# A change to a kernel

A Trainium2 kernel in raw Bass. Each change is traced through the code before it is run; then its result is given, and at the end why.

## The inputs

From the reference program:

~~~python
D_MODEL = 1024
BATCH = 1
SEQ = 256
DEPTH = 1
DEC_BATCH = 1
DEC_SEQ = 1024
PAST_LEN = 128
HEAD_DIM = 64
MIX_WIDTH = D_MODEL
ATTN_WIDTH = MIX_WIDTH // 2
GMLP_WIDTH = MIX_WIDTH - ATTN_WIDTH
N_ATTN_HEADS = ATTN_WIDTH // HEAD_DIM
N_GMLP_GROUPS = GMLP_WIDTH // HEAD_DIM
IN_PROJ_WIDTH = 3 * ATTN_WIDTH + 2 * GMLP_WIDTH
GMLP_CHUNK = 128
DILATED_BRANCHES = ((128, 1), (512, 4), (2048, 16))
ATTN_BLOCK = 64
N_REL_BUCKETS = 32
REL_MAX_DISTANCE = 1024
N_EXPERTS = 16
EC_CAPACITY_FACTOR = 2
D_FF_EXPERT = 2816
DEEPNORM_ALPHA = (2 * DEPTH) ** 0.25
DEEPNORM_BETA = (8 * DEPTH) ** -0.25
LN_EPS = 1e-5
kernel_name = 'hybrid_dilated_attn_gmlp_ec_moe_encoder'
_drawn_inputs = setup_inputs
def setup_inputs(seed: int = 0) -> dict:
    key = jax.random.key(seed)
    ks = jax.random.split(key, 20)
    f32 = jnp.float32
    nrm = lambda k, shape, s: jax.random.normal(k, shape, f32) * s
    return {
        'x_prompt': nrm(ks[0], (BATCH, SEQ, D_MODEL), 1.0),
        'x_sample': nrm(ks[1], (DEC_BATCH, DEC_SEQ, D_MODEL), 1.0),
        'rel_bias_table': nrm(ks[2], (N_REL_BUCKETS, N_ATTN_HEADS), 0.5),
        'w_in': nrm(ks[3], (DEPTH, D_MODEL, IN_PROJ_WIDTH), D_MODEL ** -0.5),
        'b_in': nrm(ks[4], (DEPTH, IN_PROJ_WIDTH), 0.02),
        'gmlp_ln_g': 1.0 + nrm(ks[5], (DEPTH, GMLP_WIDTH), 0.02),
        'gmlp_ln_b': nrm(ks[6], (DEPTH, GMLP_WIDTH), 0.02),
        'gmlp_w_s': nrm(ks[7], (DEPTH, N_GMLP_GROUPS, GMLP_CHUNK, GMLP_CHUNK), GMLP_CHUNK ** -0.5),
        'gmlp_b_s': 1.0 + nrm(ks[8], (DEPTH, N_GMLP_GROUPS, GMLP_CHUNK), 0.02),
        'w_out': nrm(ks[9], (DEPTH, MIX_WIDTH, D_MODEL), MIX_WIDTH ** -0.5 * DEEPNORM_BETA),
        'ln1_g': 1.0 + nrm(ks[10], (DEPTH, D_MODEL), 0.02),
        'ln1_b': nrm(ks[11], (DEPTH, D_MODEL), 0.02),
        'w_router': nrm(ks[12], (DEPTH, D_MODEL, N_EXPERTS), D_MODEL ** -0.5),
        'w_gate': nrm(ks[13], (DEPTH, N_EXPERTS, D_MODEL, D_FF_EXPERT), D_MODEL ** -0.5),
        'w_up': nrm(ks[14], (DEPTH, N_EXPERTS, D_MODEL, D_FF_EXPERT), D_MODEL ** -0.5),
        'w_down': nrm(ks[15], (DEPTH, N_EXPERTS, D_FF_EXPERT, D_MODEL), D_FF_EXPERT ** -0.5 * DEEPNORM_BETA),
        'ln2_g': 1.0 + nrm(ks[16], (DEPTH, D_MODEL), 0.02),
        'ln2_b': nrm(ks[17], (DEPTH, D_MODEL), 0.02),
    }
def setup_inputs(seed=0):
    import zlib
    import numpy as np
    out = dict(_drawn_inputs(seed))
    spreads = {}
    factors = {'b_in': 4.726,
     'gmlp_ln_g': 28.297,
     'gmlp_ln_b': 29.089,
     'gmlp_b_s': 32.613,
     'ln1_b': 2.676,
     'ln2_g': 8.137,
     'ln2_b': 8.21,
     'rel_bias_table': 5.874,
     'ln1_g': 2.688}
    for name, (base, spread) in spreads.items():
        noise = np.random.default_rng([zlib.crc32(name.encode()), seed]).standard_normal(out[name].shape)
        drawn = base * np.exp(spread * noise) if base else spread * noise
        out[name] = __import__('jax').numpy.asarray(drawn.astype(out[name].dtype))
    for name, factor in factors.items():
        out[name] = (out[name] * factor).astype(out[name].dtype)
    return out
~~~

## The kernel

This version passes the check below. Parts that the changes do not touch are left out, as marked.

~~~python
import math
from contextlib import ExitStack
import numpy as np
import concourse.bass as bass
from concourse import mybir
F32 = mybir.dt.float32
F32R = mybir.dt.float32r
U32 = mybir.dt.uint32
ALU = mybir.AluOpType
ACT = mybir.ActivationFunctionType
AX_X = mybir.AxisListType.X
P = 128
D = 1024
KT = D // P
L_PROMPT, L_SAMPLE = 256, 1024
TOKENS = L_PROMPT + L_SAMPLE
TILES = TOKENS // P
PT = L_PROMPT // P
HEADS, HD = 8, 64
AW = HEADS * HD
E_IN = 5 * AW
EXPERTS, FF = 16, 2816
FT = FF // P
CAP_P, CAP_S = 2 * L_PROMPT // EXPERTS, 2 * L_SAMPLE // EXPERTS
# ... lines 25 to 27 left out
N_BUCKETS, MAX_DIST = 32, 1024
REL = 2 * L_SAMPLE
# ... lines 30 to 32 left out
CHUNKS = [(c, min(CHUNK, FF - c)) for c in range(0, FF, CHUNK)]
NC = len(CHUNKS)
# ... lines 35 to 40 left out
QUARTER = 256
# ... lines 42 to 58 left out
def relative_rows():
# ... lines 60 to 67 left out
    rows = np.zeros((N_BUCKETS + 1, REL), np.float32)
    rows[bucket, np.arange(REL)] = 1.0
    rows[N_BUCKETS] = np.where(count > 0, np.log(np.maximum(count, 1)), MASKED)
    return rows
def build(nc, a, outs):
# ... lines 73 to 80 left out
    with ExitStack() as ctx:
        def sem(name):
            return ctx.enter_context(nc.semaphore(name))
        psum = ctx.enter_context(nc.psum_tensor("banks", [P, 8, 512], F32))
        HI, LO = 0, 1
        def place(name, start, *shape, dt=F32):
            with ExitStack() as alone:
                if start:
                    alone.enter_context(nc.sbuf_tensor(name + "_below", [P, start], F32))
                return alone.enter_context(nc.sbuf_tensor(name, [P, *shape], dt))[(slice(None),) * (1 + len(shape))]
# ... lines 91 to 110 left out
        def q_tile(et):
            return qT_first[:, et, :] if et < 3 else qT_last[:, 0, :]
        relT = [place(f"relT{i}", at, BIAS_W) for i, at in enumerate((30720, 4352))]
        scored = place("scored", 6272, 2, L_SAMPLE)
        probs = [place(f"probs{i}", at, L_SAMPLE) for i, at in enumerate((8320, 9344, 10368, 11392))]
        probsT = [place(f"probsT{i}", at, KT, P) for i, at in enumerate((12416, 13440, 14464, 15488))]
        q_parts = [place(f"q_parts{i}", at, TOKENS, dt=F32R) for i, at in enumerate((0, 16512))]
# ... lines 118 to 123 stand in the diff
        ln1_g, ln1_b = ln1[:, 0, :], ln1[:, 1, :]
        wr = place("w_router", 27648, KT, 32)
        lpart = place("logit_parts", 27904, P)
        addup = place("sum_of_four", 28032, EXPERTS)
        x_again = place("x_again", 16384, 2, D)
        wout_front = place("wout_parts_front", 0, 8, D, dt=F32R)
        wout_back = place("wout_parts_back", 37888, 8, D, dt=F32R)
        catT = place("catT_parts", 28672, 2, 2, KT, P, dt=F32R)
# ... lines 132 to 134 left out
        x1T = place("x1T", 14336, 2, KT, P)
        aff_a = place("aff_rows", 18432, L_SAMPLE // 2)
        aff_b = place("aff_rows_next", 16384, L_SAMPLE // 2)
# ... lines 138 to 171 left out
        ident = place("ident", 52480, P)
# ... lines 173 to 182 left out
        den = place("den", 52784, 8)
        rden = place("rden", 52800, 4)
# ... lines 185 to 191 left out
        s_job = sem("job_done")
        s_free = {"act": sem("freed_by_act"), "dve": sem("freed_by_dve")}
        s_rel_out, s_relT = sem("rel_stored"), [sem(f"relT_in{i}") for i in range(2)]
        s_gelu = sem("gelu_done")
        s_stat, s_rstd, s_vn = sem("stats_done"), sem("rstd_ready"), sem("vn_ready")
        s_pool = sem("pool_chain")
# ... lines 198 to 205 stand in the diff
        s_kq, s_rest = sem("qk_high"), sem("qk_rest")
        s_dup = [[sem(f"parts_in{i}{j}") for j in range(2)] for i in range(2)]
        s_zero = sem("zero_rows")
        s_catTc, s_mix = sem("catT_copied"), sem("mix_done")
        s_res = sem("resid_done")
        s_x1, s_ax1, s_x1st = sem("x1_ready"), sem("ax1_ready"), [sem(f"x1_stored{i}") for i in range(2)]
# ... lines 212 to 238 left out
        CH = [(0, 512), (512, 512), (1024, 256)]
# ... lines 240 to 255 left out
        for n, (_, _, eng) in enumerate(jobs):
            freed.append(1 + sum(e == eng for _, _, e in jobs[:n]))
# ... lines 258 to 262 left out
        PAIRS = L_SAMPLE // P // 2
        ROUNDS = HEADS * PAIRS
        PER_HEAD = 2 * PAIRS + 1
        SHORT_ROUND = 1
        S_TILE = PT
        def tile_no(R, i):
            h, r = divmod(R, PAIRS)
# ... lines 270 to 275 stand in the diff
            h, r = divmod(R, PAIRS)
            return (PAIRS + 1) * h + r + 1 + (r >= SHORT_ROUND)
        def short_scores_done(h):
            return (PAIRS + 1) * h + SHORT_ROUND + 1
        pair_uses = []
        for R in range(ROUNDS + 2):
            if R < ROUNDS:
                pair_uses += [("scores", tile_no(R, 0)), ("scores", tile_no(R, 1))]
            if short_scored_in(R - 2):
                pair_uses += [("turned", short_no((R - 2) // PAIRS))]
            if 1 <= R <= ROUNDS:
                pair_uses += [("turned", tile_no(R - 1, 0)), ("turned", tile_no(R - 1, 1))]
        bank_pair = {use: 2 * (n % 3) for n, use in enumerate(pair_uses)}
        used_before = {use: pair_uses[n - 3] for n, use in enumerate(pair_uses) if n >= 3}
        value_groups = []
        for R in range(ROUNDS):
            if R == ROUNDS - 2:
                value_groups.append((short_no(HEADS - 1),))
            value_groups.append((tile_no(R, 0), tile_no(R, 1)))
            if short_scored_in(R - 1) and R < ROUNDS - 2:
                value_groups.append((short_no((R - 1) // PAIRS),))
        group_of = {n: g for g, tiles in enumerate(value_groups) for n in tiles}
        taken_out = [2 * g for g in range(len(value_groups))]
        def value_bank(R):
            return 7 if R == ROUNDS - 1 else 6
        PIECES = [(0, L_PROMPT), (L_PROMPT, L_SAMPLE)]
        OF_PIECE = [slice(L_SAMPLE, TOKENS), slice(0, L_SAMPLE)]
        def parts_col(token):
            return (token - L_PROMPT) % TOKENS
# ... lines 305 to 312 left out
        HIGH_STEPS = [(what, piece) for piece in (1, 0) for what in ("k", "q")]
        HIGH_AT = {0: (0,), 1: (1,), 2: (2, 3)}
        REST_STEPS = [(what, c) for what in ("k", "q") for c in range(L_PROMPT, TOKENS, L_PROMPT)] + \
# ... lines 316 to 336 left out
        def unit_src(e, u):
            if u < GU_UNITS:
                c, ks, kind = chunk_of(u)
                c0, n = CHUNKS[c]
# ... lines 341 to 347 left out
        def _(sp):
# ... lines 349 to 358 left out
            sp.dma_start(gln_g, a["gmlp_ln_g"][0:1, :].to_broadcast([P, AW])).then_inc(s_const, 16)
            sp.dma_start(gln_b, a["gmlp_ln_b"][0:1, :].to_broadcast([P, AW])).then_inc(s_const, 16)
# ... lines 361 to 363 left out
            sp.dma_start(v_bias, a["b_in"][0:1, 2 * AW:3 * AW].to_broadcast([P, AW])).then_inc(s_const, 16)
# ... lines 365 to 368 left out
            for i in range(2):
                for e in range(AW // P):
                    sp.dma_start(bsT[HD * i:HD * i + HD, e, :],
                                 a["gmlp_b_s"][0, 2 * e + i:2 * e + i + 1, :].to_broadcast([HD, P])).then_inc(s_bs, 16)
            load_win(2)
            sp.wait_ge(s_free["dve"], freed[rel_jobs[-1]])
            sp.dma_start(rel_d[:, :], rel_bias[0:HEADS, :]).then_inc(s_rel_out, 16)
            for n in range(3, len(WUNITS)):
                load_win(n)
            def load_relT(h):
                if h >= 2:
                    sp.wait_ge(s_scored, PER_HEAD * (h - 1))
# ... lines 381 to 387 left out
            for i, name in enumerate(("ln1_g", "ln1_b")):
                sp.dma_start(ln1[:, i, :], a[name][0:1, :].to_broadcast([P, D])).then_inc(s_ln1, 16)
# ... lines 390 to 395 left out
            def copy_parts(h, piece):
# ... lines 397 to 400 left out
                sp.dma_start(k_high[slot][there, cols].bitcast(F32), k_high[slot][here, cols].bitcast(F32)).then_inc(done, 16)
                if piece == 1:
                    sp.wait_ge(s_kq, len(HIGH_STEPS) * (h - 1) + HIGH_STEPS.index(("q", piece)) + 1)
                    sp.dma_start(by_tiles(q_again[slot][there, :].bitcast(F32)),
                                 by_tiles(q_parts[slot][here, cols].bitcast(F32))[:, again_tiles(h), :]).then_inc(done, 16)
                sp.wait_ge(s_rest, len(REST_STEPS) * (h - 1) + REST_OF_PIECE[piece]["k"])
                for half in (here, there)[0:1 + piece]:
                    sp.dma_start(k_low[slot][half, cols].bitcast(F32), kT[here, h // 2, tokens]).then_inc(done, 16)
                sp.wait_ge(s_rest, len(REST_STEPS) * (h - 1) + REST_OF_PIECE[piece]["q"])
                sp.dma_start(q_parts[slot][there, cols].bitcast(F32), q_tile(h // 2)[here, tokens]).then_inc(done, 16)
# ... lines 411 to 421 left out
            for piece in range(2):
                sp.wait_ge(s_dup[1][piece], PARTS_IN[piece] * (HEADS // 2))
            sp.dma_start(wout[:, 6:8, :], w_rows[:, 6:8, :]).then_inc(s_wout, 16)
            sp.dma_start(wout[:, 0:4, :], w_rows[:, 0:4, :]).then_inc(s_wout, 16)
            sp.wait_ge(s_pv, len(value_groups))
            load_x(0)
            load_x(1)
            for t in range(TILES):
# ... lines 430 to 432 left out
                rows = slice(tile_at(t) * P, (tile_at(t) + 1) * P)
                sp.dma_start(x1_d[rows, :], x1[:, t % 2]).then_inc(s_x1st[t % 2], 16)
                sp.wait_ge(s_ax1, t + 1)
                sp.dma_start(acc_d[rows, :], ax1[:, t % 2]).then_inc(s_x1st[t % 2], 16)
# ... lines 437 to 448 left out
            for i, name in enumerate(("ln2_g", "ln2_b")):
                sp.dma_start(ln2[:, i, :], a[name][0:1, :].to_broadcast([P, D])).then_inc(s_ln2, 16)
# ... lines 451 to 456 left out
        def _(pe):
# ... lines 458 to 460 left out
            def job(name):
                n = jn[0]
                assert jobs[n][0] == name
                if n >= 8:
                    eng, c = jobs[n - 8][2], freed[n - 8]
                    if c > waited[eng]:
                        pe.wait_ge(s_free[eng], c)
                        waited[eng] = c
# ... lines 469 to 474 left out
            def turn_x(t):
                pe.wait_ge(s_x[t], 16)
                for i in range(2):
                    bank, _ = job("xT")
# ... lines 479 to 481 left out
            def rows_unit(name, w, t):
                bank, _ = job(name)
# ... lines 484 to 497 left out
            for i in range(4):
                bank, _ = job("rel")
# ... lines 500 to 502 left out
            for i in range(2):
                bank, _ = job("ws")
# ... lines 505 to 507 left out
            for u, (name, half, _) in enumerate(WUNITS):
                if u == 0:
                    continue
                if (name, half) == ("v", 0):
                    pe.wait_ge(s_free["act"], freed[rel_jobs[-1] + 2])
                    for t in range(TILES):
                        bank, _ = job("gm")
# ... lines 515 to 521 left out
                if name in ("q", "k", "gu"):
                    for _ in range(6):
                        bank, (et, c) = job(name)
                        j, (c0, cn) = et % 2, CH[c]
                        for k in range(KT):
                            last = three_parts(bank[:, 0:cn], lambda p: w[:, p, k, j * P:(j + 1) * P],
                                               lambda p: x_parts[:, p, k, c0:c0 + cn], k == 0, k == KT - 1)
                        last.then_inc(s_job, 1)
                else:
                    for t in range(TILES):
                        rows_unit(name, w, t)
            freed_in_all = {eng: sum(e == eng for _, _, e in jobs) for eng in ("act", "dve")}
            pe.wait_ge(s_free["act"], freed_in_all["act"] - 2)
            pe.wait_ge(s_free["dve"], freed_in_all["dve"])
# ... lines 536 to 542 stand in the diff
                    pe.wait_ge(s_sh[piece], 3 + piece)
                    pe.wait_ge(s_sl[piece], 2 + piece)
                else:
                    pe.wait_ge(s_dup[h % 2][piece], PARTS_IN[piece] * ((h + 1) // 2))
            def scores(R):
                h, r = divmod(R, PAIRS)
                if r == 0:
                    parts_ready(h, 1)
                first = [0, 0]
                for i in range(2):
                    first[i] = pair_free(("scores", tile_no(R, i)))
                    q0 = (2 * r + i) * P
                    for c in range(2):
                        nc.tensor.matmul(psum[:, first[i] + c, :], q_parts[h % 2][:, q0:q0 + P],
                                         k_high[h % 2][:, c * 512:c * 512 + 512], start=True, stop=False)
                if r == SHORT_ROUND:
                    parts_ready(h, 0)
                    if h < 2:
                        pe.wait_ge(s_zero, h + 1)
                    if h:
                        pe.wait_ge(s_scored, short_no(h - 1) + 1)
                    for j in range(PT):
                        q0 = parts_col(j * P)
                        out, q = psum[:, 7, j * L_PROMPT:(j + 1) * L_PROMPT], q_parts[h % 2][:, q0:q0 + P]
                        nc.tensor.matmul(out, q, k_high[h % 2][:, OF_PIECE[0]], start=True, stop=False)
                        last = nc.tensor.matmul(out, q, k_low[h % 2][:, OF_PIECE[0]], start=False, stop=True)
                    last.then_inc(s_qk, 1)
                for c in range(2):
                    for i in range(2):
                        half, tile = slice(HD * i, HD * i + HD), 2 * r + i
                        q = q_parts[h % 2][half, tile * P:(tile + 1) * P] if i == h % 2 else q_again[h % 2][half, r * P:(r + 1) * P]
                        last = nc.tensor.matmul(psum[:, first[i] + c, :], q, k_low[h % 2][half, c * 512:c * 512 + 512],
# ... lines 575 to 589 stand in the diff
                else:
                    pe.wait_ge(s_scored, short_no(HEADS - 1) + 1)
                for k in range(KT):
                    for i in range(2):
                        last = nc.tensor.matmul(psum[HD * i:HD * i + HD, bank, 0:P], v_rows[:, S_TILE + k, h * HD:(h + 1) * HD],
                                                probsT[tiles[i] % 4][:, k, :], start=k == 0, stop=k == KT - 1)
# ... lines 596 to 602 stand in the diff
                    for j in range(PT):
                        last = nc.tensor.matmul(psum[HD * j:HD * j + HD, 6, P:2 * P], v_rows[:, k, h * HD:(h + 1) * HD],
                                                probsT[n % 4][:, PT * j + k, :], start=k == 0, stop=k == PT - 1)
                last.then_inc(s_pv, 1)
            for R in range(ROUNDS):
                scores(R)
# ... lines 609 to 614 stand in the diff
                if short_scored_in(R - 2):
                    turn_probs(short_no((R - 2) // PAIRS), PT * PT)
# ... lines 617 to 626 stand in the diff
                    pe.wait_ge(s_catTc, t + 1)
                    if t >= 2:
                        pe.wait_ge(s_res, t - 1)
                for n, k in enumerate(W_ORDER):
                    if t == 0 and j == 0:
                        pe.wait_ge(s_ol, n + 1)
                    if j == 0 and n == 2 and t >= 2:
                        logits(t - 2)
                    if j == 1 and n == KT // 2 and t >= 1:
                        x1_transposes(t - 1)
                    last = three_parts(psum[:, 2 + 2 * (t % 2) + j, :], lambda p: catT[:, p, t % 2, k, :],
                                       lambda p: w_out_part(p, k)[:, j * 512:(j + 1) * 512], n == 0, n == KT - 1)
                if j == 1:
                    last.then_inc(s_mix, 1)
            def x1_transposes(t):
                pe.wait_ge(s_x1, t + 1)
                if t == 0:
                    pe.wait_ge(s_att, 2 * len(value_groups))
# ... lines 645 to 662 left out
            def aff_transpose(t):
# ... lines 664 to 666 left out
                nc.tensor.transpose(psum[:, 1, 0:P], aff[:, t % 2, :], ident).then_inc(s_affT, 1)
# ... lines 668 to 683 left out
            nc.tensor.transpose(psum[:, 1, 0:80], top_idf[0:80, :], ident[0:80, 0:80]).then_inc(s_topT, 1)
# ... lines 685 to 687 left out
            nc.tensor.transpose(psum[:, 2, 0:80], id4[0:80, :], ident[0:80, 0:80]).then_inc(s_topT, 1)
# ... lines 689 to 740 left out
            def hidden_transposes(e, c):
# ... lines 742 to 747 left out
                nc.tensor.transpose(psum[0:n // 4, up_bank, 0:P], hid_p[:, c % 2, 0:n // 4], ident).then_inc(s_hT, 1)
# ... lines 749 to 796 left out
        def _(act):
            act.dma_start(rowb, a["b_in"][0:1, 4 * AW:5 * AW].to_broadcast([P, AW])).then_inc(s_rowb, 16)
            act.dma_start(table[0:N_BUCKETS, :], a["rel_bias_table"]).then_inc(s_rel_in, 16)
            def split_win(u):
# ... lines 801 to 803 left out
                nc.scalar.copy(win_parts[:, HI, u % 2], win_raw[:, u % 2]).then_inc(s_wh, 1)
            def first_high(piece):
                (c0, cn), (here, there) = PIECES[piece], halves(0)
                tokens, cols = slice(c0, c0 + cn), OF_PIECE[piece]
                nc.scalar.copy(k_high[0][here, cols], kT[here, 0, tokens]).then_inc(s_sh[piece], 1)
                nc.scalar.copy(q_parts[0][here, cols], q_tile(0)[here, tokens]).then_inc(s_sh[piece], 1)
                nc.scalar.copy(k_high[0][there, cols], kT[here, 0, tokens]).then_inc(s_sh[piece], 1)
# ... lines 811 to 815 left out
            for n, (name, arg, eng) in enumerate(jobs):
# ... lines 817 to 836 left out
                bank = psum[:, n % 8, :]
                if name == "gu":
                    et, c = arg
                    c0, cn = CH[c]
# ... lines 841 to 843 left out
                    nc.scalar.activation(gmT[:, et, c0:c0 + cn], bank[:, 0:cn], ACT.Gelu_apprx_tanh, bias=b_u[:, et:et + 1],
                                         scale=1.0).then_inc(s_free["act"], 1)
                elif name == "ws":
                    nc.scalar.copy(wsT[:, arg], bank.rearrange("p (g q) -> p g q", q=P)).then_inc(s_free["act"], 1)
                else:
                    et, c = arg
                    c0, cn = CH[c]
                    if name == "k" and arg == (0, 0):
                        nc.scalar.mul(b_qk[:, 0:4], b_qk[:, 0:4], -(HD ** -0.5)).then_inc(s_bq, 1)
# ... lines 853 to 856 left out
                    nc.scalar.activation(dst, bank[:, 0:cn], ACT.Identity, bias=b,
                                         scale=-(HD ** -0.5) if name == "q" else 1.0).then_inc(s_free["act"], 1)
# ... lines 859 to 861 left out
            def split_high(h, step):
                what, piece = HIGH_STEPS[step]
                c0, cn = PIECES[piece]
                here = halves(h)[0]
                if h >= 2 and step == 0:
                    act.wait_ge(s_qk, (PAIRS + 1) * (h - 1))
                src = (q_tile(h // 2) if what == "q" else kT[:, h // 2, :])[here, c0:c0 + cn]
                nc.scalar.copy((q_parts if what == "q" else k_high)[h % 2][here, OF_PIECE[piece]], src).then_inc(s_kq, 1)
            def probs_copy(n, blocks):
                act.wait_ge(s_pt, n + 1)
                if n >= 4:
                    act.wait_ge(s_pv, group_of[n - 4] + 1)
                b = bank_pair["turned", n]
                src = psum[:, b:b + 2, :].rearrange("p b (k c) -> p (b k) c", c=P)[:, 0:blocks, :]
                nc.scalar.copy(probsT[n % 4][:, 0:blocks, :], src).then_inc(s_ptc, 1)
            def exponent(n):
# ... lines 878 to 896 stand in the diff
                tokens = slice(tile_at(t) * P, (tile_at(t) + 1) * P)
                nc.scalar.copy(catT[:, HI, t % 2, 4:8], gmT[:, :, tokens])
                nc.scalar.copy(catT[:, HI, t % 2, 0:4], attT[:, :, tokens]).then_inc(s_ch, 1)
            def wout_high(k):
                nc.scalar.copy(w_out_part(HI, k), wout[:, k, :]).then_inc(s_oh, 1)
            act.wait_ge(s_free["act"], sum(e == "act" for _, _, e in jobs))
            act.wait_ge(s_job, len(jobs))
            first_high(0)
            for R in range(ROUNDS + 1):
# ... lines 906 to 911 stand in the diff
                    probs_copy(short_no((R - 2) // PAIRS), PT * PT)
                if R == ROUNDS - 1:
# ... lines 914 to 920 stand in the diff
                    short_exponents(R // PAIRS)
                if R // PAIRS + 1 < HEADS:
                    for step in HIGH_AT.get(R % PAIRS, ()):
                        split_high(R // PAIRS + 1, step)
                if R == ROUNDS - PAIRS:
                    act.wait_ge(s_wout_gm, 16)
                    act.wait_ge(s_qk, (PAIRS + 1) * (HEADS - 1))
# ... lines 928 to 933 stand in the diff
                if k == 2:
                    act.wait_ge(s_pv, len(value_groups))
                if k == 3:
                    act.wait_ge(s_ol, W_ORDER.index(1) + 1)
                wout_high(k)
            act.wait_ge(s_att, 2 * len(value_groups))
            for t in range(TILES + 2):
                if t >= 2:
# ... lines 942 to 945 left out
                    nc.scalar.copy(lpart, psum[:, 1, 0:P]).then_inc(s_lpc, 1)
# ... lines 947 to 949 left out
                    nc.scalar.activation(aff_e[:, m % 2], psum[:, 1, 0:EXPERTS], ACT.Exp, bias=smx[:, m % 2:m % 2 + 1], scale=1.0,
                                         accum_out=ssum[:, m % 2:m % 2 + 1]).then_inc(s_sexp, 1)
                if t + 1 < TILES:
                    cat_copy(t + 1)
                if 1 <= t <= TILES:
# ... lines 955 to 962 left out
                    nc.scalar.copy(x1T[:, m % 2], psum[:, 6:8, :].rearrange("p b (k c) -> p (b k) c", c=P)).then_inc(s_x1Tc, 1)
            def xs_copy(e):
                banks = xs_banks(e)
                for b in range(2):
                    act.wait_ge(s_xsT, 2 * e + b + 1)
                    nc.scalar.copy(xs_parts[:, HI, 4 * b:4 * b + 4, :], psum[:, banks[b], :].rearrange("p (k c) -> p k c", k=4)).then_inc(s_xsH, 1)
# ... lines 969 to 985 left out
            def hidden_high(e, c):
# ... lines 987 to 989 left out
                nc.scalar.copy(h_parts[:, HI, f0:f0 + nf, :], psum[:, gate_bank, 0:nf * P].rearrange("p (f s) -> p f s", s=P)).then_inc(s_hh, 1)
# ... lines 991 to 993 left out
                else:
                    quarters = psum[0:64, up_bank, 0:P].rearrange("p (f i s) -> p f i s", i=2, s=CAP_P)
                    nc.scalar.copy(h_short[0:64, f0:f0 + 2, :], quarters[:, :, 0, :])
                    nc.scalar.copy(h_short[64:P, f0:f0 + 2, :], quarters[:, :, 1, :]).then_inc(s_hp, 1)
# ... lines 998 to 1003 left out
            def ys_short(e):
                act.wait_ge(s_raw, e * NB + NB)
                nc.scalar.activation(ys_p, psum[:, short_bank(e, NC), 0:QUARTER], ACT.Copy, scale=gates[:, 1, e:e + 1]).then_inc(s_ys, 1)
            def normalise(i):
                act.wait_ge(s_frs, i + 1)
                nc.scalar.activation(fin[i % FIN_RING], fin[i % FIN_RING], ACT.Identity,
                                     bias=nmr[:, i:i + 1], scale=rstd[:, i:i + 1]).then_inc(s_norm, 1)
# ... lines 1011 to 1016 left out
            def unit_high(n):
# ... lines 1018 to 1020 left out
                nc.scalar.copy(w_parts[:, HI, n % SPLIT, :], raw[:, n % RING, :]).then_inc(s_hi, 1)
# ... lines 1022 to 1048 left out
        def _(dve):
            chain = [0]
            def link(ins):
                chain[0] += 1
                ins.then_inc(s_dch, 1)
                dve.wait_ge(s_dch, chain[0])
# ... lines 1055 to 1061 left out
            def gmlp_norm(t):
                dve.wait_ge(s_rstd, t + 1)
                link(nc.vector.scalar_tensor_tensor(vn[:, t, :], vn[:, t, :], mv[:, t, 0:1], gln_g, ALU.subtract, ALU.mult))
                nc.vector.scalar_tensor_tensor(vn[:, t, :], vn[:, t, :], rstd[:, t:t + 1], gln_b, ALU.mult, ALU.add).then_inc(s_vn, 1)
# ... lines 1066 to 1072 left out
            for n, (name, arg, eng) in enumerate(jobs):
# ... lines 1074 to 1079 left out
                bank = psum[:, n % 8, :]
                done = lambda ins: ins.then_inc(s_free["dve"], 1)
# ... lines 1082 to 1123 left out
            def first_low(piece):
# ... lines 1125 to 1127 left out
                low(k_low[0][here, cols], kT[here, 0, tokens], k_high[0][here, cols]).then_inc(s_sl[piece], 1)
                dve.wait_ge(s_sh[piece], 2)
                low(q_parts[0][there, cols], q_tile(0)[here, tokens], q_parts[0][here, cols]).then_inc(s_sl[piece], 1)
                if piece == 1:
                    low(k_low[0][there, cols], kT[here, 0, tokens], k_high[0][here, cols]).then_inc(s_sl[piece], 1)
            def biased(h, qt, src, n, cols, col):
                hi = qt * P + L_SAMPLE - 1
                lo = hi - (cols.stop - cols.start - 1)
                return nc.vector.tensor_tensor_reduce(out=scored[:, n % 2, cols], in0=src, in1=relT[h % 2][:, lo:hi + 1][:, ::-1], scale=1.0,
                                                      scalar=3e38, op0=ALU.add, op1=ALU.min, accum_out=nmx[:, col:col + 1])
            def add_bias(R, i):
                h, r = divmod(R, PAIRS)
                n = tile_no(R, i)
                dve.wait_ge(s_qk, scores_done(R))
                if n >= 2:
                    dve.wait_ge(s_probs, n - 1)
                if r == 0 and i == 0:
                    dve.wait_ge(s_relT[h % 2], 16 * (h // 2 + 1))
                b = bank_pair["scores", n]
                biased(h, 2 * r + i, psum[:, b:b + 2, :].rearrange("p b c -> p (b c)"), n, slice(0, L_SAMPLE), n % 4 * 2).then_inc(s_scored, 1)
            def add_short_bias(h):
                n = short_no(h)
                dve.wait_ge(s_qk, short_scores_done(h))
                dve.wait_ge(s_probs, n - 1)
                for j in range(PT):
# ... lines 1153 to 1175 stand in the diff
                low(catT[:, LO, t % 2, 4:8], gmT[:, :, tokens], catT[:, HI, t % 2, 4:8])
                low(catT[:, LO, t % 2, 0:4], attT[:, :, tokens], catT[:, HI, t % 2, 0:4]).then_inc(s_catTc, 1)
            def wout_low(k):
# ... lines 1179 to 1187 stand in the diff
            for slot in range(2):
                nc.vector.memset(k_low[slot][halves(slot)[1], OF_PIECE[0]].bitcast(F32), 0.0).then_inc(s_zero, 1)
# ... lines 1190 to 1200 stand in the diff
                    dve.wait_ge(s_pv, group_of[short_no((R - 3) // PAIRS)] + 1)
                if R >= 2:
# ... lines 1203 to 1216 stand in the diff
                dve.wait_ge(s_xa[t % 2], 16 * (t // 2 + 1))
                r = resid[:, t % 2]
                if t >= 2:
                    dve.wait_ge(s_x1, t - 1)
                link_res(nc.vector.scalar_tensor_tensor(r, x_again[:, t % 2], ALPHA, psum[:, 2 + 2 * (t % 2):4 + 2 * (t % 2), :]
                                                        .rearrange("p b c -> p (b c)"), ALU.mult, ALU.add), t)
                dve.wait_ge(s_stat, TILES + t)
                for i in range(2):
                    ins = nc.vector.bn_stats(stats[:, i, :], r[:, i * 512:(i + 1) * 512])
                link(ins)
# ... lines 1227 to 1230 left out
                link(nc.vector.scalar_tensor_tensor(r, r, mv[:, t, 0:1], ln1_g, ALU.subtract, ALU.mult))
# ... lines 1232 to 1237 left out
                nc.vector.scalar_tensor_tensor(x1[:, t % 2], r, rstd[:, t:t + 1], ln1_b, ALU.mult, ALU.add).then_inc(s_x1, 1)
            def link_res(ins, t):
                ins.then_inc(s_res, 1)
                dve.wait_ge(s_res, t + 1)
            def soft_max(t):
# ... lines 1243 to 1246 left out
                nc.vector.tensor_scalar(smx[:, t % 2:t % 2 + 1], lmx, -1.0, None, ALU.mult).then_inc(s_smx, 1)
            def soft_norm(t):
# ... lines 1249 to 1251 left out
                dve.wait_ge(s_aff, t) if t else dve.wait_ge(s_att, 2 * len(value_groups))
                link(nc.vector.reciprocal(rden[:, 0:1], ssum[:, t % 2:t % 2 + 1]))
                nc.vector.tensor_scalar(aff[:, t % 2, 0:EXPERTS], aff_e[:, t % 2], rden[:, 0:1], None, ALU.mult).then_inc(s_aff, 1)
            def aff_copy(t):
                dve.wait_ge(s_affT, t + 1)
                half, col = divmod(t, 4)
# ... lines 1258 to 1268 left out
            nc.vector.tensor_tensor(addup, addup, ident[:, 96:96 + EXPERTS], ALU.add).then_inc(s_addup, 1)
            dve.wait_ge(s_ol, KT)
# ... lines 1271 to 1332 left out
            nc.vector.tensor_scalar(out_idx[:, 0:1], psum[:, 1, EXPERTS - 1:EXPERTS], -float(L_PROMPT), None, ALU.add).then_inc(s_idx, 1)
# ... lines 1334 to 1338 left out
            def hidden(e, c):
# ... lines 1340 to 1345 left out
                nc.vector.tensor_tensor(hid[:, c % 2, 0:n], sg[:, c % 2, 0:n], up, ALU.mult).then_inc(s_mul, 1)
            def hidden_short(e, c):
# ... lines 1348 to 1351 left out
                nc.vector.tensor_tensor(hid_p[:, c % 2, 0:n4], sg_p[:, c % 2, 0:n4], psum[:, short_bank(e, c), n4:2 * n4], ALU.mult).then_inc(s_mul_p, 1)
# ... lines 1353 to 1357 left out
            def final_stats(i):
# ... lines 1359 to 1362 left out
                for j in range(2):
                    ins = nc.vector.bn_stats(fin_stats[:, j, :], t[:, j * 512:(j + 1) * 512])
# ... lines 1365 to 1393 left out
            def last_stats(rows, count, mv_t):
                for j in range(2):
                    ins = nc.vector.bn_stats(fin_stats[0:count, j, :], rows[0:count, j * 512:(j + 1) * 512])
# ... lines 1397 to 1399 left out
            def last_norm(rows, count, g, ready):
# ... lines 1401 to 1403 left out
                nc.vector.scalar_tensor_tensor(r, r, rstd[0:count, g:g + 1], ln2_b[0:count], ALU.mult, ALU.add).then_inc(s_lfin, 1)
# ... lines 1405 to 1409 left out
            for g in range(4):
                on = slice(32 * g, 32 * g + 32)
                ins = nc.vector.scalar_tensor_tensor(xs_p[0:CAP_P, g * QUARTER:(g + 1) * QUARTER], psum[on, short_bank(EXPERTS - 1, NC), 0:QUARTER],
# ... lines 1413 to 1417 left out
            for half in range(2):
                c = slice(512 * half, 512 * half + 512)
                ins = nc.vector.scalar_tensor_tensor(xs[:, c], psum[:, pair(EXPERTS - 1, NC)[half], :], gates[:, 0, EXPERTS - 1:EXPERTS], xs[:, c],
# ... lines 1421 to 1425 left out
        def _(pool):
            chain = [0]
            def link(ins):
                chain[0] += 1
                ins.then_inc(s_pool, 1)
                pool.wait_ge(s_pool, chain[0])
            nc.gpsimd.memset(ident, 0.0).then_inc(s_ident, 1)
# ... lines 1433 to 1445 left out
            def take_high_away(h, step):
                what, c0 = REST_STEPS[step]
                here, cols = halves(h)[0], slice(c0, c0 + L_PROMPT)
                pool.wait_ge(s_kq, len(HIGH_STEPS) * (h - 1) + HIGH_STEPS.index((what, int(c0 > 0))) + 1)
# ... lines 1450 to 1492 left out
            for i in range(TILES):
                link(final_rstd(i, i, P))
                nc.gpsimd.tensor_scalar(nmr[:, i:i + 1], mv[:, i, 0:1], rstd[:, i:i + 1], -1.0, ALU.mult, ALU.mult).then_inc(s_frs, 1)
# ... lines 1496 to 1528 left out
~~~

## The check

Each version is built for the chip and then run in the instruction-level simulator with its race detector on. The run must end, and the outputs must be finite and agree with the reference within bounds. A version can fail by a data race, a semaphore race, a deadlock, NaN or inf, wrong values, a read of memory that it has not written, or a refusal by the build. The simulator fills memory that was never written with NaN and refuses most reads of bytes that still belong to an earlier tile.

## Change 1, to the kernel above

~~~diff
--- before.py
+++ after.py
@@ -118,6 +118,8 @@
         k_high = [place(f"k_high{i}", at, TOKENS, dt=F32R) for i, at in enumerate((1280, 17792))]
         k_low = [place(f"k_low{i}", at, TOKENS, dt=F32R) for i, at in enumerate((2560, 19072))]
         q_again = [place(f"q_again{i}", at, L_SAMPLE // 2, dt=F32R) for i, at in enumerate((3840, 29952))]
+        inv_den, inv_short, over_den, over_short = (place(name, at, P) for name, at in (("inv_den", 30464), ("inv_den_short", 30592),
+                                                                                       ("over_den", 20352), ("over_den_short", 32640)))
         wout = place("wout_raw", 43008, KT, D)
         attT = place("attT", 20480, HEADS // 2, TOKENS)
         ln1 = place("ln1", 25600, 2, D)
@@ -198,8 +200,10 @@
         s_dch = sem("dve_chain")
         s_bq = sem("bq_scaled")
         s_qk, s_scored, s_probs = sem("qk_done"), sem("scored"), sem("probs_ready")
-        s_soft = sem("probs_normalised")
-        s_pt, s_ptc, s_pv, s_att = sem("probsT_done"), sem("probsT_copied"), sem("pv_done"), sem("att_out")
+        s_inv, s_inv_p = sem("den_inverted"), sem("den_inverted_short")
+        s_turned, s_turned_p = sem("inverse_turned"), sem("inverse_turned_short")
+        s_over, s_over_p = sem("inverse_copied"), sem("inverse_copied_short")
+        s_pt, s_ptc, s_ptd, s_pv, s_att = sem("probsT_done"), sem("probsT_copied_by_act"), sem("probsT_copied_by_dve"), sem("pv_done"), sem("att_out")
         s_wout_gm = sem("wout_gm_in")
         s_wout, s_ln1, s_xa = sem("wout_in"), sem("ln1_in"), [sem(f"x_again{i}") for i in range(2)]
         s_sh, s_sl = [sem(f"first_head_high{i}") for i in range(2)], [sem(f"first_head_low{i}") for i in range(2)]
@@ -270,6 +274,18 @@
             return PER_HEAD * h + 2 * r + i + (r > SHORT_ROUND)
         def short_no(h):
             return PER_HEAD * h + 2 * SHORT_ROUND + 2
+        SECOND = {tile_no(R, 1): R for R in range(ROUNDS)}
+        def copied(eng, n):
+            if n in SECOND:
+                eng.wait_ge(s_ptd, SECOND[n] + 1)
+            else:
+                eng.wait_ge(s_ptc, 1 + sum(m not in SECOND for m in range(n)))
+        def round_of(n):
+            return SECOND[n] if n in SECOND else SECOND[n + 1]
+        def den_cols(n):
+            if n in SECOND or n + 1 in SECOND:
+                return 2 * (SECOND.get(n, SECOND.get(n + 1)) % 2) + (n in SECOND)
+            return 4
         def short_scored_in(R):
             return 0 <= R < ROUNDS and R % PAIRS == SHORT_ROUND
         def scores_done(R):
@@ -536,7 +552,10 @@
             def pair_free(use):
                 if use in used_before:
                     what, n = used_before[use]
-                    pe.wait_ge(s_scored if what == "scores" else s_ptc, n + 1)
+                    if what == "scores":
+                        pe.wait_ge(s_scored, n + 1)
+                    else:
+                        copied(pe, n)
                 return bank_pair[use]
             def parts_ready(h, piece):
                 if h == 0:
@@ -575,15 +594,26 @@
                                                 start=False, stop=True)
                 last.then_inc(s_qk, 1)
             def turn_probs(n, blocks):
-                pe.wait_ge(s_soft, n + 1)
+                pe.wait_ge(s_probs, n + 1)
                 b = pair_free(("turned", n))
                 for k in range(blocks):
                     last = nc.tensor.transpose(psum[:, b + k // 4, k % 4 * P:(k % 4 + 1) * P], probs[n % 4][:, k * P:(k + 1) * P], ident)
                 last.then_inc(s_pt, 1)
+            def turn_inverse(R):
+                pe.wait_ge(s_inv, R + 1)
+                if R:
+                    pe.wait_ge(s_over, R)
+                nc.tensor.transpose(psum[:, 6, 2 * P:3 * P], inv_den, ident).then_inc(s_turned, 1)
+            def turn_short_inverse(h):
+                pe.wait_ge(s_inv_p, h + 1)
+                if h:
+                    pe.wait_ge(s_over_p, h)
+                nc.tensor.transpose(psum[:, 6, 3 * P:4 * P], inv_short, ident).then_inc(s_turned_p, 1)
             def values(R):
                 h = R // PAIRS
                 tiles = tile_no(R, 0), tile_no(R, 1)
-                pe.wait_ge(s_ptc, tiles[1] + 1)
+                copied(pe, tiles[0])
+                copied(pe, tiles[1])
                 bank = value_bank(R)
                 if bank == 6:
                     pe.wait_ge(s_att, taken_out[group_of[tiles[0]]])
@@ -596,7 +626,7 @@
                 last.then_inc(s_pv, 1)
             def short_values(h):
                 n = short_no(h)
-                pe.wait_ge(s_ptc, n + 1)
+                copied(pe, n)
                 if h == HEADS - 1:
                     pe.wait_ge(s_att, taken_out[group_of[n]])
                 for k in range(PT):
@@ -609,6 +639,10 @@
                 if R == 0:
                     pe.wait_ge(s_free["act"], freed_in_all["act"])
                 if R >= 2:
+                    turn_inverse(R - 2)
+                if short_scored_in(R - 3):
+                    turn_short_inverse((R - 3) // PAIRS)
+                if R >= 2:
                     values(R - 2)
                 if short_scored_in(R - 3):
                     short_values((R - 3) // PAIRS)
@@ -617,10 +651,13 @@
                 if R >= 1:
                     turn_probs(tile_no(R - 1, 0), KT)
                     turn_probs(tile_no(R - 1, 1), KT)
+            turn_short_inverse(HEADS - 1)
             short_values(HEADS - 1)
             turn_probs(tile_no(ROUNDS - 1, 0), KT)
             turn_probs(tile_no(ROUNDS - 1, 1), KT)
+            turn_inverse(ROUNDS - 2)
             values(ROUNDS - 2)
+            turn_inverse(ROUNDS - 1)
             values(ROUNDS - 1)
             def mix(t, j):
                 if j == 0:
@@ -878,19 +915,33 @@
                 act.wait_ge(s_scored, n + 1)
                 if n >= 4:
                     act.wait_ge(s_pt, n - 3)
+                if round_of(n) >= 2:
+                    act.wait_ge(s_inv, round_of(n) - 1)
                 col = n % 4 * 2
                 nc.scalar.activation(probs[n % 4][:, :], scored[:, n % 2, :], ACT.Exp, bias=nmx[:, col:col + 1],
-                                     scale=-1.0, accum_out=den[:, col:col + 1]).then_inc(s_probs, 1)
+                                     scale=-1.0, accum_out=den[:, den_cols(n):den_cols(n) + 1]).then_inc(s_probs, 1)
             def short_exponents(h):
                 n = short_no(h)
                 act.wait_ge(s_scored, n + 1)
                 if n >= 4:
                     act.wait_ge(s_pt, n - 3)
+                if h:
+                    act.wait_ge(s_inv_p, h)
                 for j in range(PT):
                     col, cols = n % 4 * 2 + j, slice(j * L_PROMPT, (j + 1) * L_PROMPT)
                     ins = nc.scalar.activation(probs[n % 4][:, cols], scored[:, n % 2, cols], ACT.Exp, bias=nmx[:, col:col + 1],
-                                               scale=-1.0, accum_out=den[:, col:col + 1])
+                                               scale=-1.0, accum_out=den[:, den_cols(n) + j:den_cols(n) + j + 1])
                 ins.then_inc(s_probs, 1)
+            def over_copy(R):
+                act.wait_ge(s_turned, R + 1)
+                if R:
+                    act.wait_ge(s_att, taken_out[group_of[tile_no(R - 1, 0)]] + 2)
+                nc.scalar.copy(over_den, psum[:, 6, 2 * P:3 * P]).then_inc(s_over, 1)
+            def over_short_copy(h):
+                act.wait_ge(s_turned_p, h + 1)
+                if h:
+                    act.wait_ge(s_att, taken_out[group_of[short_no(h - 1)]] + 2)
+                nc.scalar.copy(over_short, psum[:, 6, 3 * P:4 * P]).then_inc(s_over_p, 1)
             def cat_copy(t):
                 if t >= 2:
                     act.wait_ge(s_mix, t - 1)
@@ -906,6 +957,10 @@
                 if R == ROUNDS - 1:
                     act.wait_ge(s_att, taken_out[group_of[tile_no(ROUNDS - PAIRS, 0)]] + 2)
                     cat_copy(0)
+                if 2 <= R < ROUNDS:
+                    over_copy(R - 2)
+                if short_scored_in(R - 3):
+                    over_short_copy((R - 3) // PAIRS)
                 if R < ROUNDS:
                     exponent(tile_no(R, 0))
                 if short_scored_in(R - 2):
@@ -914,7 +969,6 @@
                     exponent(tile_no(R, 1))
                 if R >= 1:
                     probs_copy(tile_no(R - 1, 0), KT)
-                    probs_copy(tile_no(R - 1, 1), KT)
                 if R < ROUNDS - 1:
                     exponent(tile_no(R, 1))
                 if short_scored_in(R):
@@ -928,6 +982,8 @@
                     wout_high(4)
                 if R == ROUNDS - 2:
                     wout_high(5)
+            over_copy(ROUNDS - 2)
+            over_copy(ROUNDS - 1)
             act.wait_ge(s_wout, 32)
             act.wait_ge(s_scored, PER_HEAD * HEADS)
             for k in W_ORDER[2:]:
@@ -1153,23 +1209,27 @@
                     cols = slice(j * L_PROMPT, (j + 1) * L_PROMPT)
                     ins = biased(h, j, psum[:, 7, cols], n, cols, n % 4 * 2 + j)
                 ins.then_inc(s_scored, 1)
-            def normalise_probs(n, parts):
-                width = (L_SAMPLE, L_PROMPT)[parts - 1]
-                dve.wait_ge(s_probs, n + 1)
-                if n >= 2:
-                    dve.wait_ge(s_soft, n - 1)
-                r = rden[:, n % 2 * 2:n % 2 * 2 + parts]
-                link(nc.vector.reciprocal(r, den[:, n % 4 * 2:n % 4 * 2 + parts]))
-                for j in range(parts):
-                    pr = probs[n % 4][:, j * width:(j + 1) * width]
-                    ins = nc.vector.tensor_scalar(pr, pr, r[:, j:j + 1], None, ALU.mult)
-                ins.then_inc(s_soft, 1)
-            def attended(h, first_tile, group, bank, c0):
+            def invert(R):
+                dve.wait_ge(s_probs, tile_no(R, 1) + 1)
+                nc.vector.reciprocal(inv_den.rearrange("p (i c) -> p i c", c=HD),
+                                     den[:, 2 * (R % 2):2 * (R % 2) + 2].unsqueeze(2).to_broadcast([P, 2, HD])).then_inc(s_inv, 1)
+            def invert_short(h):
+                dve.wait_ge(s_probs, short_no(h) + 1)
+                nc.vector.reciprocal(inv_short.rearrange("p (i c) -> p i c", c=HD),
+                                     den[:, 4:6].unsqueeze(2).to_broadcast([P, 2, HD])).then_inc(s_inv_p, 1)
+            def second_copy(R):
+                n = tile_no(R, 1)
+                dve.wait_ge(s_pt, n + 1)
+                if n >= 4:
+                    dve.wait_ge(s_pv, group_of[n - 4] + 1)
+                b = bank_pair["turned", n]
+                nc.vector.tensor_copy(probsT[n % 4][:, :, :], psum[:, b:b + 2, :].rearrange("p b (k c) -> p (b k) c", c=P)).then_inc(s_ptd, 1)
+            def attended(h, first_tile, group, bank, c0, scale):
                 dve.wait_ge(s_pv, group + 1)
                 for i in range(2):
-                    t0 = (first_tile + i) * P
-                    nc.vector.tensor_copy(attT[HD * (h % 2):HD * (h % 2) + HD, h // 2, t0:t0 + P],
-                                          psum[HD * i:HD * i + HD, bank, c0:c0 + P]).then_inc(s_att, 1)
+                    t0, rows = (first_tile + i) * P, slice(HD * i, HD * i + HD)
+                    nc.vector.tensor_tensor(attT[HD * (h % 2):HD * (h % 2) + HD, h // 2, t0:t0 + P], psum[rows, bank, c0:c0 + P],
+                                            scale[rows, :], ALU.mult).then_inc(s_att, 1)
             def cat_low(t):
                 dve.wait_ge(s_ch, t + 1)
                 tokens = slice(tile_at(t) * P, (tile_at(t) + 1) * P)
@@ -1179,9 +1239,11 @@
                 dve.wait_ge(s_oh, W_ORDER.index(k) + 1)
                 low(w_out_part(LO, k), wout[:, k, :], w_out_part(HI, k)).then_inc(s_ol, 1)
             def long_attended(R):
-                attended(R // PAIRS, S_TILE + 2 * (R % PAIRS), group_of[tile_no(R, 0)], value_bank(R), 0)
+                dve.wait_ge(s_over, R + 1)
+                attended(R // PAIRS, S_TILE + 2 * (R % PAIRS), group_of[tile_no(R, 0)], value_bank(R), 0, over_den)
             def short_attended(h):
-                attended(h, 0, group_of[short_no(h)], 6, P)
+                dve.wait_ge(s_over_p, h + 1)
+                attended(h, 0, group_of[short_no(h)], 6, P, over_short)
             first_low(1)
             dve.wait_ge(s_job, len(jobs))
             first_low(0)
@@ -1190,11 +1252,7 @@
             nc.vector.memset(wr, 0.0).then_inc(s_wr0, 1)
             for R in range(ROUNDS):
                 add_bias(R, 0)
-                if R >= 1:
-                    normalise_probs(tile_no(R - 1, 1), 1)
                 add_bias(R, 1)
-                if short_scored_in(R - 1):
-                    normalise_probs(short_no((R - 1) // PAIRS), PT)
                 if short_scored_in(R):
                     add_short_bias(R // PAIRS)
                 if short_scored_in(R - 3):
@@ -1203,14 +1261,19 @@
                     long_attended(R - 2)
                 if short_scored_in(R - 3):
                     short_attended((R - 3) // PAIRS)
-                normalise_probs(tile_no(R, 0), 1)
+                if short_scored_in(R - 1):
+                    invert_short((R - 1) // PAIRS)
+                if R >= 1:
+                    invert(R - 1)
+                    second_copy(R - 1)
                 if R == ROUNDS - 2:
                     wout_low(4)
-            normalise_probs(tile_no(ROUNDS - 1, 1), 1)
             short_attended(HEADS - 1)
             cat_low(0)
+            second_copy(ROUNDS - 1)
             wout_low(5)
             long_attended(ROUNDS - 2)
+            invert(ROUNDS - 1)
             long_attended(ROUNDS - 1)
             def layer_norm_1(t):
                 dve.wait_ge(s_mix, t + 1)
~~~

### Trace

1. Hunks in order.
- Placement: `inv_den` 30464, `inv_den_short` 30592, `over_den` 20352, `over_den_short` 32640, each 128 words.
- Semaphores: `s_soft` goes; `s_inv`, `s_turned`, `s_over`, their short twins and `s_ptd` arrive.
- Helpers: `SECOND`, `copied`, `round_of`, `den_cols`.
- PE: `pair_free`, `values` and `short_values` use `copied`; `turn_probs` waits on `s_probs`; new transposes go into `psum[:, 6, 2P:3P]` and `3P:4P`.
- PE loop and tail: the transposes stand before the values.
- ACT: `den` columns change; `over_copy` and `over_short_copy` read bank 6; second-tile copies leave.
- DVE: normalising is replaced by `invert`, `second_copy` and a multiply in `attended`.

2. Space. `k_low[1]` ends at 19072+1280 = 20352 and `attT` starts at 20480, so `over_den` fits the gap. `q_again[1]` ends at 30464, and both inverses end at 30720, where `relT[0]` starts. The largest index there is 7*128+1023 = 1919, and the `relT[1]` gap 4352..6272 is 1920 words, so 30720+1920 = 32640 is free of the table if `BIAS_W` is 1920 (its line is left out). Tenants in left-out lines cannot be checked.

3. Does `catT` (28672..32768) trample the new buffers? Its HI half for slot 0 is 28672..29696 and its LO half for slot 0 is 30720..31744; `cat_copy(0)` and `cat_low(0)` touch only these. `inv_den` and `inv_short` lie in HI slot 1 and `over_short` in LO slot 1. `cat_copy(1)` follows `act.wait_ge(s_att, 2 * len(value_groups))`, after all their uses. No overlap in time among the printed accesses.

4. Counts. PAIRS = 4, ROUNDS = 32, PER_HEAD = 9. Head 0 numbers its tiles 0,1 | 2,3 | short 4 | 5,6 | 7,8. ACT copies 0, 2, 4, 5, 7, 9..., and `copied` asks 1, 2, 3, 4 for 0, 2, 4, 5: it agrees. At the end ACT round 31 copies short 67, then 68, and round 32 copies 70, still in order. `s_ptd` counts rounds, matching `SECOND[n] + 1`.

5. `den`. Even rounds use columns 0,1; odd rounds 2,3; short tiles 4,5. Round 2 overwrites round 0 only after `act.wait_ge(s_inv, round_of(n) - 1)`, which is 1, meaning `invert(0)` has completed. For short tiles `s_inv_p >= h` does the same. The removed `s_soft` wait is replaced in `turn_probs` by `s_probs`, and probs slots are reused after `s_pt >= n-3`. These orders hold.

6. Inverse buffers. Could `invert(R-1)` overwrite `inv_den` before the transpose of round R-2 has read it? DVE runs `long_attended(R-2)` first, whose `s_over >= R-1` follows the transpose through `s_turned`. That closes it. `over_copy(R)` waits for the two `s_att` increments of round R-1 before overwriting `over_den`.

7. Arithmetic and operands. `invert` broadcasts each reciprocal over 64 columns; after transposition, partitions 64*i..64*i+63 hold tile i's inverses by query. `scale[rows, :]` matches `psum[rows, ...]`. The multiply has one PSUM and one SBUF tensor input, allowed by the Trainium skill's page "PSUM — Partial Sum Buffer". No accumulation group in bank 6 is open when the transposes come, so `has_written` clearing costs nothing.

8. Deadlock? Middle round R = 10: PE issues `scores(10)`, then `turn_inverse(8)` needs `invert(8)`, in DVE round 9. ACT round 10 begins with `over_copy(8)`, which needs only that transpose and attended 7, from DVE round 9. DVE round 10 then reaches `long_attended(8)`; `values(8)` needs copies made in ACT and DVE rounds 9. Tail: short 7, `second_copy(31)` (tile 71, needing the short group for n-4 = 67), `long_attended(30)`, `invert(31)`, `turn_inverse(31)`, `values(31)`. Each producer stands earlier, so no cycle appears.

9. Bank 6 by engine. In the old kernel PE wrote it and DVE read it. The line `dve.wait_ge(s_pv, group_of[short_no((R - 3) // PAIRS)] + 1)` before `long_attended` holds DVE off until PE has also written the short group in other columns; the old design therefore keeps the whole bank exclusive. ACT is now a third user.

10. PE in round 2: `turn_inverse(0)` writes columns 256..383 and increments `s_turned`, then `values(0)` writes columns 0..127 of the same bank. ACT on `s_turned >= 1` runs `nc.scalar.copy(over_den, psum[:, 6, 2 * P:3 * P])`. Is there a wait in `values(0)` on `s_over`? Its waits are `copied(pe, 0)`, `copied(pe, 1)` and `s_att >= taken_out[0] = 0`. The first is met by ACT's `probs_copy(0)` in round 1, the second by `second_copy(0)` in DVE round 1. Both precede `over_copy(0)` and imply nothing about it.

11. Does some other edge order them? `over_copy(0)` does not wait on `s_pv` either. The next PE wait on `s_over` is in `turn_inverse(1)`, one round later, after `values(0)`. So an ACT read of bank 6 and PE writes to bank 6, both over all four quadrants, are unordered; the transpose's completion releases the copy just as the matmuls follow in the PE queue. The columns differ, but the same skill page says that different addresses in one bank and quadrant still collide, giving `PSUM_COLLISION`. This repeats at every bank-6 round, for example `values(8)` against `over_copy(8)`.

12. Remaining places. In round 5's pattern (R % 4 == 0), such as R = 4, DVE `long_attended(2)` waits on `s_over >= 3` but not on `s_over_p`, while ACT proceeds to `over_short_copy(0)`: two readers in bank 6, unordered. In the tail, `turn_short_inverse(7)` has only `s_inv_p >= 8` and `s_over_p >= 7`, both met early, so it may write bank 6 while DVE reads round 29's values; the `s_att` wait stands later, in `short_values`.

13. Correction to step 12: R = 4 is the round where `short_scored_in(R - 3)` holds, since 4-3 = 1; "round 5's pattern" should read R % 4 == 0. The finding is unchanged.

14. Weighing. Bytes, counts and waits for the new SBUF buffers close, and no cycle was found. The fault is shared use of bank 6: the first is `values(0)` against `over_copy(0)`, unordered on every schedule and likely to overlap in time. The values themselves would probably be right if only byte overlaps were examined, which is the main doubt. The forecast is a PSUM bank conflict reported as a race.

Verdict before the run: it fails with a data race (chance of passing: 23 in 100).

### Result

The version failed with a data race.

~~~text
PsumBankConflict: PSUM bank conflict (core 0): PE WRITE(banks) and the earlier Activation READ(banks) both use PSUM bank 6, partitions 0-31, and nothing orders them: the earlier instruction is Activation instruction #108 and engine PE is only synchronized with Activation instructions through #103.
Prior Instruction I-19636 : ACT TensorCopy wait:S[inverse_turned]>=1 out=[dt.float32@over_den_set:[[128, 128], [1, 128]]] in=[dt.float32@banks_set+3328:[[4096, 128], [1, 128]]]  update:S[inverse_copied]++1
Current Instruction I-3662 :  PE Matmult wait:S[att_out]>=0 out=[dt.float32@banks_set+3072:[[4096, 64], [1, 128]]] in=[dt.float32@probsT0_set:[[1024, 128], [1, 128]], dt.float32@v_rows_set+1024:[[5120, 128], [1, 64]]] start_tensor_calc=True stop_tensor_calc=False tile_size=(128, 64) tile_position=(0, 0) 
~~~

## Trying a fix

Steps 10 and 11 found it: Activation #108 is `over_copy(0)`, reading bank 6 at byte 3328; PE I-3662 is the first matmul of `values(0)`, whose wait is `att_out>=0`. The patch holds PE through each copy and, for step 12, moves `s_att` waits before the transposes.

~~~diff
--- before.py
+++ after.py
@@ -602,12 +602,13 @@
             def turn_inverse(R):
                 pe.wait_ge(s_inv, R + 1)
-                if R:
-                    pe.wait_ge(s_over, R)
+                pe.wait_ge(s_att, taken_out[group_of[tile_no(R, 0)]])
                 nc.tensor.transpose(psum[:, 6, 2 * P:3 * P], inv_den, ident).then_inc(s_turned, 1)
+                pe.wait_ge(s_over, R + 1)
             def turn_short_inverse(h):
                 pe.wait_ge(s_inv_p, h + 1)
-                if h:
-                    pe.wait_ge(s_over_p, h)
+                if h == HEADS - 1:
+                    pe.wait_ge(s_att, taken_out[group_of[short_no(h)]])
                 nc.tensor.transpose(psum[:, 6, 3 * P:4 * P], inv_short, ident).then_inc(s_turned_p, 1)
+                pe.wait_ge(s_over_p, h + 1)
             def values(R):
                 h = R // PAIRS
~~~

Bank 6 now passes from PE's transpose to ACT's copy, to PE's matmuls, to DVE's reads and back to PE. In round R, `over_copy(R - 2)` opens ACT's round, so PE's added wait needs only earlier work; the tail order also closes: short 7, then rounds 30 and 31. The remaining risks are a deadlock in a left-out line and another tenant of the four new buffers, likely hidden so far by the early stop. Chance of passing: 82 in 100.

The patched version passed the check.

The pass bears the forecast out: the conflict is gone and the run ended. The patched version was not run on a chip. It cures the fault, giving up overlap of each read-out with value matmuls. In the last round that wait is more than needed: `values(31)` writes bank 7. "at byte 3328" is false: +3328 counts fp32 elements. "moves `s_att` waits" is false too: the patch adds them before the transposes, and those in `values` and `short_values` stay. "opens ACT's round" fails in round 31, where `cat_copy(0)` comes first. No run tested the `s_att` waits alone.

## Why change 1 failed

The deciding rule, from the Trainium skill's PSUM page, is that engines must be kept apart by bank and quadrant, not by address. Before the change `s_pv` and `s_att` passed bank 6 between PE and DVE. A chip would be harmed if the accesses met in time: that page reports an error and wrong reads for a TensorE write against a ScalarE read. No chip run is shown.

The trace in hindsight. The trace's forecast was right. Steps 10 and 11 decided it.

Step 10 is false in "Both precede `over_copy(0)`". `second_copy(0)` comes after `invert(0)` on DVE, and `invert(0)` alone lets the transpose and the copy go, so nothing puts `second_copy(0)` before `over_copy(0)`. The conclusion stands.

Step 2 rested on the unseen `BIAS_W` and said so.

The two further conflicts of step 12 hold in the printed code, but the failing run stopped before them. Step 12 leaves out another: `turn_short_inverse(0)` does not wait for `over_copy(2)`, which may still be reading bank 6. It also leaves out the tail's `turn_inverse(30)`: `invert(30)` stands before `short_attended(7)` on DVE, so the transpose may write bank 6 while DVE reads the short group. And `values(2)` does not wait for `over_short_copy(0)`. The patched version orders all of these. Its run ended, and that supports step 8's absence of a deadlock in the failing version too, each of whose waits the patched version makes or implies.

To carry over. When a change puts a new transpose and its read-out by another engine into a PSUM bank already in use, check that every access by a different engine to that bank, in a quadrant that the read-out touches, is ordered before or after the read-out, even in other columns. Check the transpose itself in the same way against the other engines' reads and writes of those quadrants.
